# A change to a kernel

A Trainium2 kernel in raw Bass. Each change is traced through the code before it is run; then its result is given, and at the end why.

## The inputs

From the reference program:

~~~python
D_MODEL = 1024
BATCH = 1
SEQ = 1024
DEPTH = 1
DEC_BATCH = 8
DEC_SEQ = 1
PAST_LEN = 4096
PAGE_SIZE = 128
N_META = 16
SSD_HEADS = 8
SSD_HEAD_DIM = 64
SSD_WIDTH = SSD_HEADS * SSD_HEAD_DIM
SSD_GROUPS = 2
D_STATE = 64
CONV_W = 4
CONV_DIM = SSD_WIDTH + 2 * SSD_GROUPS * D_STATE
SSD_CHUNK = 128
MLA_HEADS = 8
QK_NOPE = 64
QK_ROPE = 32
QK_DIM = QK_NOPE + QK_ROPE
V_DIM = 64
MLA_WIDTH = MLA_HEADS * V_DIM
Q_LORA = 384
KV_LORA = 256
ROPE_THETA = 10000.0
Q_BLOCK = 128
ATTN_SCALE = QK_DIM ** -0.5
D_FF = -(-8 * D_MODEL // (3 * 256)) * 256
EPS = 1e-6
IN_COLS = SSD_WIDTH + CONV_DIM + SSD_HEADS + Q_LORA + KV_LORA + QK_ROPE
IN_SPLITS = (SSD_WIDTH, SSD_WIDTH + CONV_DIM, SSD_WIDTH + CONV_DIM + SSD_HEADS,
             SSD_WIDTH + CONV_DIM + SSD_HEADS + Q_LORA, IN_COLS - QK_ROPE)
kernel_name = 'hybrid_ssd_mla_meta_decoder_step'
~~~

The reference program's inputs, by name, type and shape:

~~~text
x_prompt: float32 [1, 1024, 1024]
x_sample: float32 [8, 1, 1024]
cache_kv_latent: float32 [1, 320, 128, 256]
cache_k_rope: float32 [1, 320, 128, 32]
state_conv: float32 [1, 8, 3, 768]
state_ssm: float32 [1, 8, 8, 64, 64]
page_table: int32 [8, 32]
meta_tokens: float32 [16, 1024]
attn_norm_g: float32 [1, 1024]
w_in: float32 [1, 1024, 1960]
conv_w: float32 [1, 4, 768]
conv_b: float32 [1, 768]
dt_bias: float32 [1, 8]
a_log: float32 [1, 8]
d_skip: float32 [1, 8]
ssd_norm_g: float32 [1, 512]
q_norm_g: float32 [1, 384]
w_uq: float32 [1, 384, 768]
kv_norm_g: float32 [1, 256]
w_ukv: float32 [1, 256, 1024]
q_head_g_nope: float32 [1, 64]
q_head_g_rope: float32 [1, 16]
k_head_g_nope: float32 [1, 64]
k_head_g_rope: float32 [1, 16]
mla_out_g: float32 [1, 512]
w_out: float32 [1, 1024, 1024]
ffn_norm_g: float32 [1, 1024]
w_gate: float32 [1, 1024, 2816]
w_up: float32 [1, 1024, 2816]
w_down: float32 [1, 2816, 1024]
~~~

## The kernel

This version passes the check below. Parts that the changes do not touch are left out, as marked.

~~~python
import math
from contextlib import ExitStack
import concourse.bass as bass
from concourse import mybir
F32 = mybir.dt.float32
F32R = mybir.dt.float32r
I32 = mybir.dt.int32
ALU = mybir.AluOpType
ACT = mybir.ActivationFunctionType
AXX = mybir.AxisListType.X
RMAX = bass.bass_isa.ReduceOp.max
ds = bass.ds
P = 128
# ... lines 14 to 23 left out
SW = SH * SP_
CONV = SW + 2 * SG * SN
CT = CONV // P
H, NOPE, ROPE, VD = 8, 64, 32, 64
HALF = ROPE // 2
QK = NOPE + ROPE
QL, KL = 384, 256
# ... lines 31 to 37 left out
SCALE = QK ** -0.5
NEG = -1e30
KM = (SW + H * VD) // P
# ... lines 41 to 66 left out
    shape.insert(axis, n)
    return ap.unsqueeze(axis).to_broadcast(shape)
# ... lines 69 to 74 stand in the diff
    def sem(name):
        sems.append(nc.alloc_semaphore("t_" + name))
        return sems[-1]
    ps = ctx.enter_context(nc.psum_tensor("t_ps", [P, 8, 512], F32))
    w_in = regions.wide.views()("t_w_in", [P, KD, IN])
    stout, rawl = sb("stout", [P, 2, P]), sb("rawl", [3, CONV])
    ys, lat, kr, v = sb("ys", [P, SW]), sb("lat", [P, KL]), sb("kr", [P, ROPE]), sb("v", [P, SW])
    qT, kT = sb("qT", [QK, H, P]), sb("kT", [QK, H, P])
    assert nc.sbuf_base <= regions.wide.base + 4 * (2 * H * T + KD * (SEQ + NS))
    w_uq = sb("w_uq", [P, QL // P, H * QK])
    w_ukv = sb("w_ukv", [P, KL // P, H * (NOPE + VD)])
# ... lines 86 to 91 left out
    gqk = sb("gqk", [QK, 1])
    gk = sb("gk", [QK, 1])
# ... lines 94 to 115 left out
    conv = sb("conv", [P, CT, P])
    ex = sb("ex", [P, CT, P])
# ... lines 118 to 132 left out
    clT = sb("clT", [P, 5, P])
    q = sb("q", [P, H, QK])
    qsq = sb("qsq", [P, H, QK])
    k = sb("k", [P, H, QK])
    ksq = sb("ksq", [P, H, NOPE])
    rp = sb("rp", [P, 4, H, HALF])
# ... lines 139 to 148 left out
    xbc_ready0 xbc_ready1 xbc_copied0 xbc_copied1 z_ready z_copied dq_ready dq_copied kv_ready kv_copied
    halo_done conv_done conv_exp conv_silu z_exp z_silu dt_in dt_exp dt_w dt_ln dt_done ud_ready
    cl_squared cl_rstd cl_normed clT_ready0 clT_ready1 clT_copied0 clT_copied1
    xs_ready bT_ready xs_copied bn_copied acs_ready acs_copied bc_ready bc_taken cb_ready cb_taken
    seg_done seg_exp last_exp decay_in decay_exp cz_ready att_ready xdt_ready xw_ready dx_ready
    yd_ready yo_ready st_ready yd_taken yo_taken st_taken state_done
    q_ready kvu_ready q_copied kn_squared v_copied kn_taken kr_done kr_squared q_roped q_squared qk_sums qk_rstd
    q_normed k_normed qT_ready0 qT_ready1 kT_ready0 kT_ready1 qT_copied0 qT_copied1 kT_copied0 kT_copied1
    y_done y_squared y_rstd y_normed
    sconv_ready sconv_copied rawn_ready rawn_copied rawl_ready rawl_copied stout_ready stout_copied""".split()
    S = {n: sem(n) for n in names}
# ... lines 160 to 166 left out
    def out(ins, name):
        ins.then_inc(S[name], 1)
    def rows(t):
        return ODD if isinstance(t, int) and t == 0 else P
    def after(eng, name, n):
        if not (isinstance(n, int) and n <= 0):
            eng.wait_ge(S[name], n)
# ... lines 174 to 178 left out
    def _(sp):
# ... lines 180 to 191 left out
        def store(t):
# ... lines 193 to 198 left out
            for lo, hi, at, prompt in pieces:
                dst = a["kv_latent_prompt"][0, 0, ds(at, hi - lo), :] if prompt else a["kv_latent_sample"][0, :, 0, :]
                sp.dma_start(dst, lat[lo:hi, :]).then_inc(stored["lat"], 16)
# ... lines 202 to 234 left out
        for dst, name in ((gqk, "q"), (gk, "k")):
            load_small(dst[0:NOPE, :], a[name + "_head_g_nope"].rearrange("o d -> d o"))
            for j in range(2):
                load_small(dst[NOPE + j * HALF:NOPE + (j + 1) * HALF, :], a[name + "_head_g_rope"].rearrange("o d -> d o"))
        sp.dma_start(w_uq[:, :, :], a["w_uq"][0].rearrange("(k p) n -> p k n", p=P)).then_inc(up_weights, 16)
# ... lines 240 to 281 left out
    def _(pool):
# ... lines 283 to 285 left out
        def norm_x(t):
            R = rows(t)
            after(pool, "x_squared", t + 1)
# ... lines 289 to 306 left out
        def rope(dst, src, tmp, t, R, heads):
            c, sn = cs_now[0:R, 0:HALF], cs_now[0:R, HALF:2 * HALF]
            if heads:
                c, sn = bc(c, H, 1), bc(sn, H, 1)
                x1, x2, d1, d2 = src[:, :, 0:HALF], src[:, :, HALF:ROPE], dst[:, :, 0:HALF], dst[:, :, HALF:ROPE]
            else:
                x1, x2, d1, d2 = src[:, 0:HALF], src[:, HALF:ROPE], dst[:, 0:HALF], dst[:, HALF:ROPE]
            pool.tensor_tensor(out=tmp[0], in0=x1, in1=c, op=ALU.mult)
            pool.tensor_tensor(out=tmp[1], in0=x2, in1=sn, op=ALU.mult)
            pool.tensor_tensor(out=tmp[2], in0=x1, in1=sn, op=ALU.mult)
# ... lines 317 to 323 stand in the diff
            out(rstd(stc[0:R, 2:4], stc[0:R, 0:2]), "cl_rstd")
            pool.wait_ge(S["conv_silu"], t + 1)
            out(pool.tensor_tensor(out=cz[:, :, 0:R], in0=bc(conv[:, CT - 1, 0:R], SG, 1), in1=gmask[:, :, 0:R],
                                   op=ALU.mult), "cz_ready")
            pool_steps(pool, pool.tensor_copy(cs_now[:, :], cs[:, ds(t, 1), :].rearrange("p o d -> p (o d)")))
            free(pool, "kr", t)
            pool.wait_ge(S["kv_copied"], t + 1)
            out(rope(kr[0:R, :], kv[p][0:R, KL:N_KV], [krt[0:R, j, :] for j in range(4)], t, R, False), "kr_done")
            pool.wait_ge(S["dt_done"], t + 1)
            out(pool.tensor_tensor(out=ud[0:C, :, 0:C], in0=bc(upper[0:C, 0:C], SH, 1),
                                   in1=bc(dts[0:C, DTA, :], C, 2), op=ALU.mult), "ud_ready")
# ... lines 335 to 340 stand in the diff
                                   in1=bc(dts[0:C, DEC, :], SP_, 2), op=ALU.mult), "xw_ready")
            pool.wait_ge(S["seg_exp"], t + 1)
            pool.wait_ge(S["cb_taken"], t + 1)
            for g in range(SG):
                ins = pool.tensor_tensor(out=seg[0:C, 4 * g:4 * g + 4, 0:C], in0=seg[0:C, 4 * g:4 * g + 4, 0:C],
                                         in1=bc(cbm[0:C, g, 0:C], 4, 1), op=ALU.mult)
# ... lines 347 to 354 stand in the diff
                                                in1=stq[0:R, 4 * H:4 * H + 1].to_broadcast([R, H]), op=ALU.add))
            out(rstd(stq[0:R, 2 * H:4 * H], stq[0:R, 0:2 * H]), "qk_rstd")
            pool.wait_ge(S["qk_rstd"], t + 1)
            out(pool.tensor_tensor(out=q[0:R, :, :], in0=q[0:R, :, :], in1=bc(stq[0:R, 2 * H:3 * H], QK, 2),
                                   op=ALU.mult), "q_normed")
            out(pool.tensor_tensor(out=k[0:R, :, NOPE:QK], in0=bc(kr[0:R, :], H, 1),
# ... lines 361 to 374 stand in the diff
        act.dma_start(attn_g[:, :], a["attn_norm_g"].rearrange("o (k p) -> p (o k)", p=P)).then_inc(gain_loaded, 16)
        def copy(dst, src, name):
            out(act.activation(dst, src, ACT.Copy), name)
        def square_x(t, c, p):
            R = rows(t)
# ... lines 380 to 383 left out
            after(act, "x_normed", t)
            out(act.activation(junk[0:R, :], x[p][0:R, :], ACT.Square, scale=D ** -0.5,
                               accum_out=stx[0:R, 0:1]), "x_squared")
        def copy_xT(t):
            R = rows(t)
            after(act, "kv_ready", t)
            for j in range(2):
                act.wait_ge(S[f"xT_ready{j}"], t + 1)
                copy(xT[:, 4 * j:4 * j + 4, 0:R], ps[:, j, 0:4 * R].rearrange("p (k r) -> p k r", r=R), f"xT_copied{j}")
        def copy_xbc(t, p):
            R = rows(t)
            after(act, "halo_done", t)
            act.wait_ge(S["xbc_ready0"], t + 1)
            copy(raw[p][:, 0:4, 3:3 + R], ps[:, 2, 0:4 * R].rearrange("p (k r) -> p k r", r=R), "xbc_copied0")
            act.wait_ge(S["xbc_ready1"], t + 1)
            copy(raw[p][:, 4:6, 3:3 + R], ps[:, 3, 0:2 * R].rearrange("p (k r) -> p k r", r=R), "xbc_copied1")
            act.wait_ge(S["z_ready"], t + 1)
            after(act, "y_done", t - 1)
            copy(z[p][0:R, :], ps[0:R, 0, :], "z_copied")
        def copy_rest(t, p):
            R = rows(t)
            act.wait_ge(S["dq_ready"], t + 1)
            copy(dq[p][0:R, :], ps[0:R, 1, 0:N_DQ], "dq_copied")
            act.wait_ge(S["kv_ready"], t + 1)
            copy(kv[p][0:R, :], ps[0:R, 2, 0:N_KV], "kv_copied")
        def exp_conv(t):
            R = rows(t)
            act.wait_ge(S["conv_done"], t + 1)
            out(act.activation(ex[:, :, 0:R], conv[:, :, 0:R], ACT.Exp, scale=-1.0), "conv_exp")
# ... lines 413 to 419 left out
        copy(rawn[:, 4 * P:], ps[32:32 + ODD, 5, 0:2 * P], "rawn_copied")
        act.wait_ge(S["z_ready"], 1)
        copy(z[0][0:ODD, :], ps[64:64 + ODD, 0, :], "z_copied")
        act.wait_ge(S["dq_ready"], 1)
        copy(dq[0][0:ODD, :], ps[96:96 + ODD, 1, 0:N_DQ], "dq_copied")
        act.wait_ge(S["kv_ready"], 1)
        copy(kv[0][0:ODD, :], ps[32:32 + ODD, 2, 0:N_KV], "kv_copied")
        act.wait_ge(S["sconv_ready"], 1)
        copy(sT[:, :, :], ps[:, 3, 0:CT * N_TAPS].rearrange("p (c r) -> p c r", c=CT), "sconv_copied")
        act.wait_ge(S["xbc_ready0"], 1)
        copy(raw[0][:, 0:4, 3:3 + ODD], ps[:, 6, 0:4 * ODD].rearrange("p (k r) -> p k r", r=ODD), "xbc_copied0")
# ... lines 431 to 436 stand in the diff
            act.wait_ge(S["dt_in"], t + 1)
# ... lines 438 to 445 left out
            if after_it:
# ... lines 447 to 456 stand in the diff
            act.activation(dts[0:C, EACS, :], ps[0:C, 7, 0:SH], ACT.Exp)
            copy(dts[0:C, ACS, :], ps[0:C, 7, 0:SH], "acs_copied")
            act.wait_ge(S["bc_ready"], t + 1)
            last = ps[:, 6:8, 0:4 * C].rearrange("p b (h i) -> p b h i", i=C)[:, :, :, C - 1]
            out(act.activation(dts[:, DLAST, :].rearrange("p (b h) -> p b h", b=2), last, ACT.Exp), "last_exp")
            act.wait_ge(S["decay_in"], t + 1)
            out(act.activation(dts[0:C, DEC, :], dts[0:C, DIN, :], ACT.Exp), "decay_exp")
            act.wait_ge(S["seg_done"], t + 1)
            out(act.activation(seg[0:C, :, 0:C], seg[0:C, :, 0:C], ACT.Exp), "seg_exp")
            if ahead:
                square_x(t + 2, c + 1, p)
# ... lines 468 to 477 stand in the diff
            copy(v[0:R, :].rearrange("p (b h d) -> p b h d", b=2, d=VD), up[:, :, :, NOPE:NOPE + VD], "v_copied")
            act.wait_ge(S["kr_done"], t + 1)
            out(act.activation(junk_kr[0:R, :], kr[0:R, :], ACT.Square, scale=QK ** -0.5,
                               accum_out=stq[0:R, 4 * H:4 * H + 1]), "kr_squared")
            act.wait_ge(S["q_roped"], t + 1)
            out(act.activation(qsq[0:R, :, :], q[0:R, :, :], ACT.Square, scale=QK ** -0.5), "q_squared")
            if ahead:
# ... lines 485 to 492 left out
            for j, b in ((0, 5), (1, 4)):
                act.wait_ge(S[f"kT_ready{j}"], t + 1)
                copy(kT[:, 4 * j:4 * j + 4, 0:R], ps[0:QK, b, 0:4 * R].rearrange("p (h r) -> p h r", r=R), f"kT_copied{j}")
        exp_conv(0)
        iteration(0, 0, 0, True, True)
        act.wait_ge(stored["odd"], 16 * N_ODD_STORES)
        with act.Fori(0, 3) as i:
            act_steps.begin(i, ACT_TWO)
            iteration(i * 2 + 1, i, 1, True, True)
            iteration(i * 2 + 2, i + 1, 0, True, True)
            act_steps.end(3)
        iteration(7, 3, 1, False, True)
        iteration(8, 4, 0, False, False)
        act.wait_ge(S["rawl_ready"], 1)
        act.activation(rawl[:, 0:4 * P], ps[0:3, 6, :], ACT.Copy)
        copy(rawl[:, 4 * P:], ps[0:3, 7, 0:2 * P], "rawl_copied")
        act.wait_ge(S["stout_ready"], 1)
        copy(stout[:, :, :], ps[:, 5, 0:2 * P].rearrange("p (b n) -> p b n", b=2), "stout_copied")
    @block.vector
    def _(dve):
        def add_one_reciprocal(ap):
            dve_steps(dve, dve.tensor_scalar(ap, ap, 1.0, None, ALU.add))
            dve_steps(dve, dve.reciprocal(ap, ap))
        def norm_x(t, p):
            R = rows(t)
# ... lines 518 to 529 left out
        def convolve(t, p):
            R = rows(t)
# ... lines 532 to 536 left out
            dve.wait_ge(S["xbc_copied1"], t + 1)
            for kk in range(4):
                for j in range(CT):
# ... lines 540 to 543 left out
                    for lo, hi, src in parts:
                        o = conv[:, j, lo:hi]
# ... lines 546 to 550 left out
                if kk < 3:
                    dve_steps(dve, ins)
# ... lines 553 to 558 stand in the diff
            C = META if odd else P
            dve.wait_ge(S["dq_copied"], t + 1)
            out(dve.tensor_tensor(out=dts[0:R, V, :], in0=dq[p][0:R, 0:SH], in1=dt_b[0:R, :], op=ALU.add), "dt_in")
            dve.wait_ge(S["dt_exp"], t + 1)
# ... lines 563 to 576 stand in the diff
            dve_steps(dve, dve.tensor_scalar(dts[0:R, V, :], dts[0:R, V, :], 0.0, None, ALU.max))
            dve_steps(dve, dve.tensor_tensor(out=dts[0:R, DT, :], in0=dts[0:R, V, :], in1=dts[0:R, LN, :], op=ALU.add))
# ... lines 579 to 583 left out
            dve.wait_ge(S["last_exp"], t + 1)
# ... lines 585 to 590 left out
            out(ins, "seg_done")
            dve.wait_ge(S["cb_ready"], t + 1)
            out(dve.tensor_tensor(out=cbm[0:C, :, 0:C], in0=ps[0:C, 5, 2 * P:2 * P + 2 * C].rearrange("p (g i) -> p g i", g=SG),
                                  in1=bc(upper[0:C, 0:C], SG, 1), op=ALU.mult), "cb_taken")
            dve.wait_ge(S["z_exp"], t + 1)
            add_one_reciprocal(zex[0:R, :])
            out(dve.tensor_tensor(out=z[p][0:R, :], in0=z[p][0:R, :], in1=zex[0:R, :], op=ALU.mult), "z_silu")
            if ahead:
                norm_x(t + 2, p)
            if after_it:
# ... lines 601 to 613 left out
            dve_steps(dve, dve.tensor_tensor(out=y[0:C, :], in0=y[0:C, :], in1=dx[0:C, :], op=ALU.add))
            out(dve.tensor_tensor(out=y[0:C, :], in0=y[0:C, :], in1=z[p][0:C, :], op=ALU.mult), "y_done")
# ... lines 616 to 622 stand in the diff
            dve.wait_ge(S["last_exp"], t + 1)
            half = [slice(0, SN), slice(SN, P)]
# ... lines 625 to 633 left out
            for j, b in ((0, 7), (1, 6)):
                dve.wait_ge(S[f"qT_ready{j}"], t + 1)
                out(dve.tensor_scalar(qT[:, 4 * j:4 * j + 4, 0:R], ps[0:QK, b, 0:4 * R].rearrange("p (h r) -> p h r", r=R),
# ... lines 637 to 647 left out
        for kd in range(QL // P):
            ins = dve.tensor_scalar(w_uq[:, kd, :], w_uq[:, kd, :], qn_g[:, kd:kd + 1], None, ALU.mult)
        out(ins, "up_folded")
        dve_steps(dve, dve.tensor_tensor(out=gqk[:, :], in0=gqk[:, :], in1=gk[:, :], op=ALU.mult))
        iteration(0, 0, True, True)
        dve.wait_ge(stored["odd"], 16 * N_ODD_STORES)
        with dve.Fori(0, 3) as i:
            dve_steps.begin(i, DVE_TWO)
            iteration(i * 2 + 1, 1, True, True)
            iteration(i * 2 + 2, 0, True, True)
            dve_steps.end(3)
        iteration(7, 1, False, True)
        iteration(8, 0, False, False)
    @block.tensor
    def _(pe):
        def product(dst, lhsT, rhs, name):
            for n, (l, r) in enumerate(zip(lhsT, rhs)):
                ins = pe.matmul(dst, l, r, start=(n == 0), stop=(n == len(lhsT) - 1))
            if name:
                out(ins, name)
        def turn(dst, srcs, name):
            for d, src in zip(dst, srcs):
                ins = pe.transpose(d, src, ident[0:src.shape[0], 0:src.shape[0]])
            out(ins, name)
        def turn_x(t, p):
            R = rows(t)
            pe.wait_ge(S["x_normed"], t + 1)
            for j, before in ((0, "z_copied"), (1, "dq_copied")):
                after(pe, before, t)
                turn([ps[:, j, n * R:(n + 1) * R] for n in range(4)],
                     [x[p][0:R, kd * P:(kd + 1) * P] for kd in range(4 * j, 4 * j + 4)], f"xT_ready{j}")
        def project_xbc(t, j, cts, before):
            R = rows(t)
            pe.wait_ge(S["xT_copied0"], t + 1)
            pe.wait_ge(S["xT_copied1"], t + 1)
            after(pe, before, t)
            for n, ct in enumerate(cts):
                product(ps[:, 2 + j, n * R:(n + 1) * R],
                        [w_in[:, kd, C_XBC + ct * P:C_XBC + (ct + 1) * P] for kd in range(KD)],
                        [xT[:, kd, 0:R] for kd in range(KD)], f"xbc_ready{j}" if ct == cts[-1] else None)
        def project_x(t):
            project_xbc(t, 0, range(0, 4), "kv_copied")
        def project_bcz(t):
            R = rows(t)
            project_xbc(t, 1, range(4, 6), "xbc_copied1")
            product(ps[0:R, 0, :], [xT[:, kd, 0:R] for kd in range(KD)], [w_in[:, kd, 0:SW] for kd in range(KD)], "z_ready")
        def project_rest(t):
            R = rows(t)
            for b, lo, n, name in ((1, C_DT, N_DQ, "dq_ready"), (2, C_KV, N_KV, "kv_ready")):
                if b == 2:
# ... lines 698 to 703 stand in the diff
            if after_it:
                project_bcz(t + 1)
            pe.wait_ge(S["cl_normed"], t + 1)
# ... lines 707 to 718 stand in the diff
            product(ps[0:C, 7, 0:SH], [upper[0:C, 0:C]], [dts[0:C, DTA, :]], "acs_ready")
            pe.wait_ge(S["ud_ready"], t + 1)
# ... lines 721 to 723 left out
            for b in range(2):
                product(ps[:, 6 + b, 0:4 * C], [ones[0:C, :]], [ud[0:C, 4 * b:4 * b + 4, 0:C]], "bc_ready" if b else None)
            pe.wait_ge(S["cz_ready"], t + 1)
            pe.wait_ge(S["bn_copied"], t + 1)
            product(ps[0:C, 5, 2 * P:2 * P + 2 * C], [conv[:, 4, 0:C]], [cz[:, :, 0:C]], "cb_ready")
            if after_it:
# ... lines 730 to 746 stand in the diff
            pe.wait_ge(S["att_ready"], t + 1)
            pe.wait_ge(S["q_copied"], t + 1)
            for h in range(SH):
# ... lines 750 to 755 stand in the diff
                project_x(t + 2)
            pe.wait_ge(S["xw_ready"], t + 1)
            pe.wait_ge(S["yd_taken"], t + 1)
            product(ps[:, 4, :], [bn[0:C, 0:P]], [xw[0:C, :]], "st_ready")
# ... lines 760 to 765 stand in the diff
            pe.wait_ge(S["k_normed"], t + 1)
            for j, b, before in ((0, 5, "yo_taken"), (1, 4, "state_done")):
                pe.wait_ge(S[before], t + 1)
                turn([ps[0:QK, b, n * R:(n + 1) * R] for n in range(4)],
# ... lines 770 to 783 left out
        turn([ps[:, 3, n * N_TAPS:(n + 1) * N_TAPS] for n in range(CT)],
             [sconv[:, n * P:(n + 1) * P] for n in range(CT)], "sconv_ready")
        pe.wait_ge(S["rawn_copied"], 1)
        turn([ps[:, 6, n * ODD:(n + 1) * ODD] for n in range(4)], [rawn[:, n * P:(n + 1) * P] for n in range(4)], "xbc_ready0")
        turn([ps[:, 7, n * ODD:(n + 1) * ODD] for n in range(2)], [rawn[:, n * P:(n + 1) * P] for n in range(4, CT)],
             "xbc_ready1")
        pe.wait_ge(S["xbc_copied1"], 1)
# ... lines 791 to 793 left out
        iteration(0, 0, True, True)
        with pe.Fori(0, 3) as i:
            iteration(i * 2 + 1, 1, True, True)
            iteration(i * 2 + 2, 0, True, True)
        iteration(7, 1, False, True)
        iteration(8, 0, False, False)
        pe.wait_ge(S["qT_copied1"], NT + 1)
        turn([ps[0:3, 6 + n // 4, n % 4 * P:(n % 4 + 1) * P] for n in range(CT)],
             [raw[0][:, n, P:P + 3] for n in range(CT)], "rawl_ready")
        pe.wait_ge(S["kT_copied0"], NT + 1)
        turn([ps[:, 5, n * P:(n + 1) * P] for n in range(2)], [state[:, n * P:(n + 1) * P] for n in range(2)], "stout_ready")
# ... lines 805 to 809 left out
class Regions:
# ... lines 811 to 817 left out
    def add(self, nc, ctx):
        self.n_hi = self.arena(ctx, "n_hi", KD * (SEQ + NS))
        self.w_hi = self.arena(ctx, "w_hi", KM * D)
        self.rows = self.arena(ctx, "rows", 2 * KD * P)
# ... lines 822 to 836 left out
class QkvLoads:
    EARLY = 4
    def __init__(self, nc, ctx, s, regions):
        self.s = s
        self.q, self.k = regions.n_lo.views()("a_q", [QK, H, T]), regions.w_lo.views()("a_k", [QK, H, T])
        size = 4 * (NT + 1) * H * VD
        self.v = nc.alloc_sbuf_tensor_at("a_v", [P, NT + 1, H * VD], F32, offset=nc.sbuf_top // 32 * 32 - size)
        sem = lambda name: ctx.enter_context(nc.semaphore(name))
        self.loaded = [sem(f"a_loaded{t}") for t in range(5)]
        self.stored = {n: sem("t_stored_" + n) for n in "ys lat kr qT kT v".split()}
# ... lines 847 to 858 left out
class OutWeights:
    def __init__(self, nc, ctx, regions):
# ... lines 861 to 863 left out
        rows = regions.rows.views()
        self.ys = [rows(f"m_ys{i}", [P, SW]) for i in range(2)]
        self.at = [rows(f"m_at{i}", [P, H * VD]) for i in range(2)]
# ... lines 867 to 871 left out
        R, row, att_row = (NS, T, SEQ) if t == 0 else (P, (t - 1) * P + META, (t - 1) * P)
# ... lines 873 to 883 left out
class Pages:
    def __init__(self, nc, ctx, a, s, regions):
# ... lines 886 to 891 left out
        self.wk = sb("wk", [P, 2, H * NOPE])
        self.ident = sb("ident", [P, P])
        self.qn = sb("qn", [NOPE, H, NS])
# ... lines 895 to 897 left out
    def load_ids_and_weights(self, sp):
        sp.dma_start(self.ids[:, :], self.a["page_table"].rearrange("b n -> (b n)").unsqueeze(0)).then_inc(self.ids_loaded, 16)
        ukv = self.a["w_ukv"][0].rearrange("(c p) (h x) -> p c h x", p=P, x=NOPE + VD)
        for c in range(2):
            sp.dma_start(by_head(self.wk[:, c, :], NOPE), ukv[:, c, :, 0:NOPE]).then_inc(self.w_loaded, 16)
        sp.dma_start(self.qn[:, :, :], self.s["qT"][:, 0:NOPE, T:TOK].rearrange("h d b -> d h b")).then_inc(self.w_loaded, 16)
        for j in range(GP):
            sp.dma_start(self.qr[j * ROPE:(j + 1) * ROPE, :, :],
                         self.s["qT"][:, NOPE:QK, T:TOK].rearrange("h d b -> d h b")).then_inc(self.w_loaded, 16)
# ... lines 907 to 916 left out
def attention_block(nc, s, pages, regions, qkv):
# ... lines 918 to 944 left out
    ps = ctx.enter_context(nc.psum_tensor("a_ps", [P, 8, 512], F32))
# ... lines 946 to 949 left out
    at_rows = regions.rows.views()
# ... lines 951 to 956 left out
    att = sb("att", [P, NT, H * VD])
    atail = sb("atail", [P, H // HT, VD])
# ... lines 959 to 997 left out
    def _(sp):
# ... lines 999 to 1007 left out
        for name in ("lat", "kr"):
            sp.wait_ge(qkv.stored[name], 16 * (NT + 2))
        pages.load(sp, 1, 1)
        def store_heads(t, h0, h1):
            lo = META if t == 0 else 0
            cols = slice(h0 * VD, h1 * VD)
            sp.dma_start(s["att"][t * P + lo - META:(t + 1) * P - META, cols], att[lo:P, t, cols]).then_inc(att_stored, 16)
        def store_tail(u):
            sp.wait_ge(att_done, outputs(tails[u]))
            for j in range(HT):
                h = u * HT + j
                sp.dma_start(s["att"][SEQ - META:SEQ, h * VD:(h + 1) * VD],
# ... lines 1020 to 1047 left out
    def _(dve):
# ... lines 1049 to 1075 left out
        def finish(j):
# ... lines 1077 to 1080 left out
            cols = slice(heads[0] * VD, (heads[-1] + 1) * VD)
            dve.tensor_tensor(out=by_head(att[:, t, cols], VD), in0=by_head(ps[:, BACK_BANK, 0:len(heads) * VD], VD),
                              in1=bc(l, VD, 2), op=ALU.mult).then_inc(att_done, 1)
        def finish_tail(n):
# ... lines 1085 to 1088 left out
            dve.tensor_scalar(atail[:, u, :], ps[:, O_BANK, 0:VD], l, None, ALU.mult).then_inc(att_done, 1)
# ... lines 1090 to 1135 left out
    def _(pe):
# ... lines 1137 to 1162 left out
        def turn(n):
            pe.wait_ge(exp_done, n + 1)
            for g in range(2):
                if n >= 1:
                    pe.wait_ge(copied[g], first_turns(n) - 1 if g == 0 else n)
                if not is_tail(n):
                    t = units[n][0]
                    cols = [(i * (t + 1) + b) * P for i, h, b in blocks_of(n)[g]]
                else:
                    cols = [(g * 4 + b) * P for b in range(4)]
                for c, lo in enumerate(cols):
                    ins = pe.transpose(ps[:, 6 + g, c * P:(c + 1) * P], prob[n % 2][:, lo:lo + P], ident[:, :])
                ins.then_inc(turned[g], 1)
        def values(j):
# ... lines 1177 to 1181 left out
            for w in range(len(heads_of(j)) // 2):
# ... lines 1183 to 1190 left out
                for b in range(t + 1):
                    for i, h in enumerate(pair):
                        n, g, c = blocks[h][b]
                        pe.wait_ge(copied[g], first_turns(n) if g == 0 else n + 1)
                        for lo in range(0, VD, QT):
                            ins = pe.matmul(ps[i * VD + lo:i * VD + lo + QT, O_BANK, w * P:(w + 1) * P],
                                            v[:, qkv.slot(b), h * VD + lo:h * VD + lo + QT], pt[g][pt_slot(n)][:, c, :],
# ... lines 1198 to 1206 left out
        def tail_values(n):
            u = tails.index(n)
            pe.wait_ge(oT_copied, sum(job[-1] < n for job in jobs))
            def weigh(b, w, src):
                for i in range(HT):
                    h = u * HT + i
                    ins = pe.matmul(ps[i * QT:(i + 1) * QT, O_BANK, 0:VD], src[0:w, i * QT:(i + 1) * QT],
                                    v[0:w, qkv.slot(b), h * VD:(h + 1) * VD], start=(b == 0), stop=(b == NT))
# ... lines 1215 to 1225 left out
        for n in range(K + BACK):
            if 2 <= n < K + 2:
                turn(n - 2)
# ... lines 1229 to 1238 left out
class Decode:
    def __init__(self, nc, ctx, a, s, pages, regions):
# ... lines 1241 to 1253 left out
        self.wv = tail("s_b_wv", [P, 2, H * VD])
        self.q1, self.k1 = tail("s_b_q1", [NS, H, QK]), tail("s_b_k1", [NS, H, QK])
        self.gq, self.gk = tail("s_b_gq", [NS, QK]), tail("s_b_gk", [NS, QK])
        self.v1, self.oup = tail("s_b_v1", [NS, H * VD]), tail("s_b_oup", [NS, H * VD])
# ... lines 1258 to 1266 left out
        self.S = {n: sem(n) for n in names}
        self.pool_steps, self.dve_steps = Steps(sem("pool_steps"), "samples pool"), Steps(sem("dve_steps"), "samples dve")
    def out(self, ins, name):
        ins.then_inc(self.S[name], 1)
# ... lines 1271 to 1274 left out
    def load_new(self, sp):
        a, s = self.a, self.s
        ukv = a["w_ukv"][0].rearrange("(c p) (h x) -> p c h x", p=P, x=NOPE + VD)
        for c in range(2):
            sp.dma_start(self.wv[:, c, :].rearrange("p (h x) -> p h x", x=VD), ukv[:, c, :, NOPE:]).then_inc(self.new_loaded, 16)
# ... lines 1280 to 1282 left out
        for dst, n in ((self.gq, "q"), (self.gk, "k")):
            sp.dma_start(dst[:, 0:NOPE], a[n + "_head_g_nope"].to_broadcast([NS, NOPE])).then_inc(self.new_loaded, 16)
            for j in range(2):
                sp.dma_start(dst[:, NOPE + j * HALF:NOPE + (j + 1) * HALF],
# ... lines 1287 to 1319 left out
        S, ps, ssq, sraw, rs, steps = self.S, self.ps, self.ssq[p], self.sraw[p], self.rs, self.dve_steps
# ... lines 1321 to 1359 left out
    def merge(self, dve):
        S, steps, row = self.S, self.dve_steps, lambda i: self.mg[:, i, :]
# ... lines 1362 to 1371 left out
        dve.tensor_tensor(out=by_head(self.v1[:, :], VD), in0=by_head(self.v1[:, :], VD), in1=bc(row(self.ER), VD, 2), op=ALU.mult)
        dve.wait_ge(S["up_ready"], 1)
        steps(dve, dve.tensor_tensor(out=by_head(self.oup[:, :], VD), in0=by_head(self.ps[0:NS, 7, :], VD),
                                     in1=bc(row(self.AR), VD, 2), op=ALU.mult))
# ... lines 1376 to 1402 left out
    def up(self, pe):
        pe.wait_ge(self.new_loaded, 16 * self.N_NEW)
        pe.wait_ge(self.S["oT_copied"], NS + 1)
        for h in range(H):
            for c in range(2):
                ins = pe.matmul(self.ps[0:NS, 7, h * VD:(h + 1) * VD], self.oLT[:, c, h, :], self.wv[:, c, h * VD:(h + 1) * VD],
                                start=(c == 0), stop=(c == 1))
        self.out(ins, "up_ready")
def samples_block(nc, a, s, pages, regions, weights, d):
# ... lines 1412 to 1416 left out
    ps = d.ps
# ... lines 1418 to 1423 left out
    wk_hi = sb("wk_hi", [P, 2, H * NOPE], F32R)
    wk_lo = sb("wk_lo", [P, 2, H * NOPE], F32R)
    wkT = regions.rows.views()("s_b_wkT", [NOPE, H, 2, P])
    qabs = sb("qabs", [P, 2 + GP, NS, HP])
    qab = [sb(f"qab{i}", [P, 2 + GP, HP]) for i in range(2)]
    ksq = [sb(f"ksq{i}", [P, H * NOPE]) for i in range(2)]
# ... lines 1430 to 1442 left out
    S, pool_steps, dve_steps = d.S, d.pool_steps, d.dve_steps
# ... lines 1444 to 1446 left out
    def after(eng, name, n):
        if not (isinstance(n, int) and n <= 0):
            eng.wait_ge(S[name], n)
    @block.sync
    def _(sp):
        ukv = a["w_ukv"][0].rearrange("(c p) (h x) -> p c h x", p=P, x=NOPE + VD)
# ... lines 1453 to 1489 left out
    def _(act):
        act.wait_ge(w_loaded, 16 * N_W)
        out(act.activation(wk_hi[:, :, :], wk[:, :, :], ACT.Copy), "wk_hi_done")
        for j in (0, 2):
            act.wait_ge(S["wkT_ready"], j + 1)
            out(act.activation(wkT[:, 2 * j:2 * j + 2, :, :].rearrange("p h c l -> p (h c l)"), ps[0:NOPE, 4 + j, :], ACT.Copy), "wkT_copied")
        HIGH_AFTER = {(6, 1): 2, (7, 1): 5}
        def high_parts(b, g):
            gg = d.group_of(b, g)
            after(act, "sum_done", gg - 1)
# ... lines 1500 to 1503 left out
        def slot(b, p, g, ahead, behind):
            gg = d.group_of(b, g)
            if ahead:
# ... lines 1507 to 1509 left out
            for j in range(GP):
# ... lines 1511 to 1514 left out
                out(act.activation(ksq[j % 2][:, :], ps[:, 3 + j % 2, :], ACT.Square, scale=QK ** -0.5), "sq_done")
# ... lines 1516 to 1553 left out
    def _(pool):
        def rope_squares(b, p):
            for g in range(NG):
                pool.wait_ge(lat_loaded[p][g], (b - p + 2) * (GP * 16))
            after(pool, "krs_done", b)
# ... lines 1559 to 1566 left out
        def slot(b, p, g, ahead, behind):
            if ahead:
# ... lines 1569 to 1624 left out
    def _(dve):
# ... lines 1626 to 1635 left out
        def take_query(b, p):
            after(dve, "sc_ready", (b - 1) * NG)
            out(dve.tensor_scalar(qab[p][:, :, :], qabs[:, :, ds(b, 1), :].rearrange("p c o h -> p c (o h)"),
                                  1.0, None, ALU.mult), "qab_ready")
        def rope_sums(b):
            dve.wait_ge(S["krsq_done"], b + 1)
            dve_steps(dve, dve.tensor_reduce(d.krs[:, :], krsq[:, :, :], AXX, ALU.add))
            out(dve.tensor_scalar(d.krs[:, :], d.krs[:, :], 1.0 / QK, EPS, ALU.mult, ALU.add), "krs_done")
        def slot(b, p, g, ahead, behind):
            gg = d.group_of(b, g)
            if ahead:
# ... lines 1647 to 1650 left out
            for j in range(GP):
                dve.wait_ge(S["sq_done"], gg * GP + j + 1)
                out(dve.tensor_reduce(ssq[p][:, GP * g + j, :], by_head(ksq[j % 2][:, :], NOPE), AXX, ALU.add), "red_done")
# ... lines 1654 to 1663 left out
        for j in (1, 3):
            dve.wait_ge(S["wkT_ready"], j + 1)
            out(dve.tensor_copy(wkT[:, 2 * j:2 * j + 2, :, :].rearrange("p h c l -> p (h c l)"), ps[0:NOPE, 4 + j, :]), "wkT_copied")
# ... lines 1667 to 1707 left out
    def _(pe):
        pe.wait_ge(w_loaded, 16 * N_W)
        for j in range(4):
            for n in range(4):
                h, c = 2 * j + n // 2, n % 2
                ins = pe.transpose(ps[0:NOPE, 4 + j, n * P:(n + 1) * P], wk[:, c, h * NOPE:(h + 1) * NOPE], pages.ident[:, :])
            out(ins, "wkT_ready")
        def turn(b, p, g):
            gg = d.group_of(b, g)
            pe.wait_ge(lat_loaded[p][g], (b - p + 2) * (GP * 16))
            page = lambda j, lo, hi: latn[p][:, GP * g + j, lo:hi]
            for bank in range(2):
                after(pe, "l_done", 2 * gg + bank - 1)
                for c in range(2):
                    for j in range(2):
                        at = (c * 2 + j) * P
                        ins = pe.transpose(ps[:, bank, at:at + P], page(2 * bank + j, c * P, (c + 1) * P), pages.ident[:, :])
                out(ins, "t_ready")
            after(pe, "tc_copied", gg)
            out(pe.transpose(ps[:, 2, 0:P], krn[p][:, GP * g:GP * (g + 1), :].rearrange("p j d -> p (j d)"), pages.ident[:, :]), "tc_ready")
        def slot(b, p, g, ahead, behind):
            gg = d.group_of(b, g)
            if ahead:
                nb, ng = following(b, g)
                turn(nb, p if ng else 1 - p, ng)
# ... lines 1733 to 1750 left out
            after(pe, "sc_copied", gg)
# ... lines 1752 to 1768 left out
        turn(0, 0, 0)
# ... lines 1770 to 1787 left out
class UpWeights:
    def __init__(self, nc, ctx, regions):
# ... lines 1790 to 1792 left out
        self.raw = regions.rows.views()("gu_raw", [P, 2, KD, P])
# ... lines 1794 to 1807 left out
def mixing_block(nc, a, s, h, nT_hi, nT_lo, up, regions, weights, d):
# ... lines 1809 to 1811 left out
    ps = d.ps
    AW = H * VD
# ... lines 1814 to 1818 left out
    at_halves = up.halves.views()
# ... lines 1820 to 1828 left out
    S = {x: sem(x) for x in names}
    pool_steps, dve_steps = Steps(sem("pool_steps"), "mixing pool"), Steps(sem("dve_steps"), "mixing dve")
    block = ctx.enter_context(nc.Block())
    def out(ins, name):
        ins.then_inc(S[name], 1)
    def after(eng, name, count):
        if count > 0:
            eng.wait_ge(S[name], count)
    def tile(i):
        return i + 1 if i < LAST else 0
    def rows(i):
        return NS if i == LAST else P
# ... lines 1841 to 1843 left out
    def _(sp):
# ... lines 1845 to 1857 left out
        up.load(sp, a, 0)
    @block.gpsimd
    def _(pool):
# ... lines 1861 to 1863 left out
        def att_rstd(i):
            pool.wait_ge(S["at_squared"], i + 1)
            out(rstd(st_at[i % 2], rows(i)), "at_rstd")
        def low_parts(i):
            R = rows(i)
# ... lines 1869 to 1877 left out
        for i in range(NT + 1):
# ... lines 1879 to 1882 left out
            if i < LAST:
                pool.wait_ge(S["h_squared"], i + 1)
                out(rstd(st[i % 2], rows(i)), "h_rstd")
        up.low(pool, 0, 0, 0)
    @block.scalar
    def _(act):
# ... lines 1889 to 1906 left out
        for i in range(NT + 1):
# ... lines 1908 to 1918 left out
            if i == LAST:
                act.wait_ge(up.loaded, 32)
# ... lines 1921 to 2069 left out
def ffn_block(nc, a, ps, h, nT_hi, nT_lo, up, regions):
# ... lines 2071 to 2097 left out
    S = {x: sem(x) for x in names}
    dve_steps, pool_steps = Steps(sem("dve_steps"), "ffn dve"), Steps(sem("pool_steps"), "ffn pool")
    block = ctx.enter_context(nc.Block())
    def out(ins, name):
        ins.then_inc(S[name], 1)
# ... lines 2103 to 2114 left out
    def _(sp):
        def load_up(f):
            col = f * P if known(f) else sp.snap(f * P)
            sp.wait_ge(up.lo_done, f * 2)
# ... lines 2119 to 2258 left out
    def _(pe):
        def hidden(f, fi):
            for c in range(NC):
# ... lines 2262 to 2272 left out
                for j, name in enumerate(("gate_ready", "up_ready")):
                    if c == 0:
                        pe.wait_ge(up.lo_done, f * 2 + j + 1)
# ... lines 2276 to 2315 left out
def program(nc, a):
# ... lines 2317 to 2322 left out
    with nc.allow_non_contiguous_dma(reason="small vectors into columns"):
        with ExitStack() as kept, ExitStack() as both:
# ... lines 2325 to 2336 left out
            up = UpWeights(nc, kept, regions)
# ... lines 2338 to 2373 left out
~~~

## The check

Each version is built for the chip and then run in the instruction-level simulator with its race detector on. The run must end, and the outputs must be finite and agree with the reference within bounds. A version can fail by a data race, a semaphore race, a deadlock, NaN or inf, wrong values, a read of memory that it has not written, or a refusal by the build. The simulator fills memory that was never written with NaN and refuses most reads of bytes that still belong to an earlier tile.

## Change 1, to the kernel above

~~~diff
--- before.py
+++ after.py
@@ -69,6 +69,7 @@
 def by_head(ap, width):
     return ap.rearrange("p (h d) -> p h d", d=width)
 def tiles_block(nc, a, s, regions, loads):
+    Q_BANK, U_BANK = {True: 4, False: 0}, {True: 6, False: 2}
     ctx = ExitStack()
     sb = lambda name, shape: ctx.enter_context(nc.sbuf_tensor("t_" + name, shape, F32))
     sems = []
@@ -317,7 +318,11 @@
             pool_steps(pool, pool.tensor_tensor(out=tmp[3], in0=x2, in1=c, op=ALU.mult))
             pool.tensor_tensor(out=d1, in0=tmp[0], in1=tmp[1], op=ALU.subtract)
             return pool.tensor_tensor(out=d2, in0=tmp[2], in1=tmp[3], op=ALU.add)
-        def iteration(t, p, ahead):
+        def rope_q(t):
+            R = rows(t)
+            pool.wait_ge(S["q_copied"], t + 1)
+            out(rope(q[0:R, :, NOPE:QK], q[0:R, :, NOPE:QK], [rp[0:R, j, :, :] for j in range(4)], t, R, True), "q_roped")
+        def iteration(t, p, ahead, after_it):
             R = rows(t)
             C = META if R == ODD else P
             pool.wait_ge(S["cl_squared"], t + 1)
@@ -335,6 +340,8 @@
             pool.wait_ge(S["xs_copied"], t + 1)
             out(pool.tensor_tensor(out=by_head(dx[0:C, :], SP_), in0=by_head(xs[0:C, :], SP_),
                                    in1=bc(d_skip[0:C, :], SP_, 2), op=ALU.mult), "dx_ready")
+            if not after_it:
+                rope_q(t)
             pool.wait_ge(S["decay_exp"], t + 1)
             pool.wait_ge(S["xdt_ready"], t + 1)
             out(pool.tensor_tensor(out=by_head(xw[0:C, :], SP_), in0=by_head(xdt[0:C, :], SP_),
@@ -347,8 +354,8 @@
             out(ins, "att_ready")
             if ahead:
                 norm_x(t + 2)
-            pool.wait_ge(S["q_copied"], t + 1)
-            out(rope(q[0:R, :, NOPE:QK], q[0:R, :, NOPE:QK], [rp[0:R, j, :, :] for j in range(4)], t, R, True), "q_roped")
+            if after_it:
+                rope_q(t)
             pool.wait_ge(S["qk_sums"], t + 1)
             pool.wait_ge(S["kr_squared"], t + 1)
             pool_steps(pool, pool.tensor_tensor(out=stq[0:R, H:2 * H], in0=stq[0:R, H:2 * H],
@@ -361,14 +368,14 @@
                                    in1=bc(stq[0:R, 3 * H:4 * H], ROPE, 2), op=ALU.mult), "k_normed")
             pool.wait_ge(S["y_squared"], t + 1)
             out(rstd(sty[0:C, 2:4], sty[0:C, 0:2]), "y_rstd")
-        iteration(0, 0, True)
+        iteration(0, 0, True, True)
         with pool.Fori(0, 3) as i:
             pool_steps.begin(i, POOL_TWO)
-            iteration(i * 2 + 1, 1, True)
-            iteration(i * 2 + 2, 0, True)
+            iteration(i * 2 + 1, 1, True, True)
+            iteration(i * 2 + 2, 0, True, True)
             pool_steps.end(3)
-        iteration(7, 1, False)
-        iteration(8, 0, False)
+        iteration(7, 1, False, True)
+        iteration(8, 0, False, False)
     @block.scalar
     def _(act):
         act.preload_act_table_set("natural_log_exp_and_others")
@@ -431,6 +438,11 @@
         act.wait_ge(S["xbc_ready1"], 1)
         copy(raw[0][:, 4:6, 3:3 + ODD], ps[:, 7, 0:2 * ODD].rearrange("p (k r) -> p k r", r=ODD), "xbc_copied1")
         copy_xT(1)
+        def copy_q(t, after_it):
+            R = rows(t)
+            b = Q_BANK[after_it]
+            act.wait_ge(S["q_ready"], t + 1)
+            copy(q[0:R, :, :].rearrange("p (b h) d -> p b (h d)", b=2), ps[0:R, b:b + 2, 0:4 * QK], "q_copied")
         def iteration(t, c, p, ahead, after_it):
             R = rows(t)
             C = META if R == ODD else P
@@ -447,10 +459,15 @@
                 copy_xbc(t + 1, 1 - p)
             act.wait_ge(S["clT_ready0"], t + 1)
             copy(clT[:, 0:4, 0:R], ps[:, 4, 0:4 * R].rearrange("p (k r) -> p k r", r=R), "clT_copied0")
+            if not after_it:
+                act.wait_ge(S["clT_ready1"], t + 1)
+                copy(clT[:, 4, 0:R], ps[:, 5, 0:R], "clT_copied1")
+                copy_q(t, after_it)
             act.wait_ge(S["xs_ready"], t + 1)
             copy(xs[0:R, :], ps[0:R, 6, :], "xs_copied")
             act.wait_ge(S["bT_ready"], t + 1)
-            copy(clT[:, 4, 0:R], ps[:, 5, 0:R], "clT_copied1")
+            if after_it:
+                copy(clT[:, 4, 0:R], ps[:, 5, 0:R], "clT_copied1")
             nb = 2 if R == ODD else 1
             copy(bn[0:R, 0:nb * P], ps[0:R, 5, P:(1 + nb) * P], "bn_copied")
             act.wait_ge(S["acs_ready"], t + 1)
@@ -468,10 +485,10 @@
             if after_it:
                 copy_rest(t + 1, 1 - p)
                 exp_conv(t + 1)
-            act.wait_ge(S["q_ready"], t + 1)
-            copy(q[0:R, :, :].rearrange("p (b h) d -> p b (h d)", b=2), ps[0:R, 4:6, 0:4 * QK], "q_copied")
+            if after_it:
+                copy_q(t, after_it)
             act.wait_ge(S["kvu_ready"], t + 1)
-            up = ps[0:R, 6:8, :].rearrange("p b (h d) -> p b h d", d=NOPE + VD)
+            up = ps[0:R, U_BANK[after_it]:U_BANK[after_it] + 2, :].rearrange("p b (h d) -> p b h d", d=NOPE + VD)
             out(act.activation(ksq[0:R, :, :].rearrange("p (b h) d -> p b h d", b=2), up[:, :, :, 0:NOPE],
                                ACT.Square, scale=QK ** -0.5), "kn_squared")
             free(act, "v", t)
@@ -553,6 +570,11 @@
             out(ins, "conv_done")
             if odd:
                 out(dve.tensor_copy(raw[0][:, :, P:P + 3], raw[0][:, :, META:META + 3]), "halo_done")
+        def silu(t):
+            R = rows(t)
+            dve.wait_ge(S["conv_exp"], t + 1)
+            add_one_reciprocal(ex[:, :, 0:R])
+            out(dve.tensor_tensor(out=conv[:, :, 0:R], in0=conv[:, :, 0:R], in1=ex[:, :, 0:R], op=ALU.mult), "conv_silu")
         def iteration(t, p, ahead, after_it):
             R = rows(t)
             odd = R == ODD
@@ -563,14 +585,15 @@
             dve_steps(dve, dve.tensor_scalar(dts[0:R, W, :], dts[0:R, U, :], 1.0, None, ALU.add))
             out(dve.scalar_tensor_tensor(out=dts[0:R, W1, :], in0=dts[0:R, W, :], scalar=-1.0, in1=dts[0:R, U, :],
                                          op0=ALU.add, op1=ALU.subtract), "dt_w")
-            dve.wait_ge(S["conv_exp"], t + 1)
-            add_one_reciprocal(ex[:, :, 0:R])
-            out(dve.tensor_tensor(out=conv[:, :, 0:R], in0=conv[:, :, 0:R], in1=ex[:, :, 0:R], op=ALU.mult), "conv_silu")
+            if after_it:
+                silu(t)
             dve.wait_ge(S["cl_rstd"], t + 1)
             free(dve, "lat", t)
             dve.tensor_scalar(cq[0:R, :], dq[p][0:R, SH:N_DQ], stc[0:R, 2:3], None, ALU.mult)
             out(dve.scalar_tensor_tensor(out=lat[0:R, :], in0=kv[p][0:R, 0:KL], scalar=stc[0:R, 3:4], in1=kvn_g[0:R, :],
                                          op0=ALU.mult, op1=ALU.mult), "cl_normed")
+            if not after_it:
+                silu(t)
             dve.wait_ge(S["dt_ln"], t + 1)
             dve.wait_ge(S["dt_w"], t + 1)
             dve.tensor_tensor(out=dts[0:R, LN, :], in0=dts[0:R, LN, :], in1=dts[0:R, W1, :], op=ALU.subtract)
@@ -616,7 +639,8 @@
             dve.wait_ge(S["qk_rstd"], t + 1)
             dve.wait_ge(S["v_copied"], t + 1)
             out(dve.tensor_tensor(out=k[0:R, :, 0:NOPE].rearrange("p (b h) d -> p b h d", b=2),
-                                  in0=ps[0:R, 6:8, :].rearrange("p b (h d) -> p b h d", d=NOPE + VD)[:, :, :, 0:NOPE],
+                                  in0=ps[0:R, U_BANK[after_it]:U_BANK[after_it] + 2, :].rearrange(
+                                      "p b (h d) -> p b h d", d=NOPE + VD)[:, :, :, 0:NOPE],
                                   in1=bc(stq[0:R, 3 * H:4 * H].rearrange("p (b h) -> p b h", b=2), NOPE, 3),
                                   op=ALU.mult), "kn_taken")
             dve.wait_ge(S["st_ready"], t + 1)
@@ -698,6 +722,11 @@
                     pe.wait_ge(S["xbc_copied0"], t + 1)
                 product(ps[0:R, b, 0:n], [xT[:, kd, 0:R] for kd in range(KD)],
                         [w_in[:, kd, lo:lo + n] for kd in range(KD)], name)
+        def queries(t, after_it):
+            R, w = rows(t), 4 * QK
+            for b in range(2):
+                product(ps[0:R, Q_BANK[after_it] + b, 0:w], [clT[:, n, 0:R] for n in range(3)],
+                        [w_uq[:, n, b * w:(b + 1) * w] for n in range(3)], "q_ready" if b else None)
         def iteration(t, p, ahead, after_it):
             R = rows(t)
             C = META if R == ODD else P
@@ -707,12 +736,20 @@
             after(pe, "kT_copied1", t)
             turn([ps[:, 4, n * R:(n + 1) * R] for n in range(4)],
                  [cq[0:R, n * P:(n + 1) * P] for n in range(3)] + [lat[0:R, 0:P]], "clT_ready0")
+            if not after_it:
+                after(pe, "kT_copied0", t)
+                turn([ps[:, 5, 0:R]], [lat[0:R, P:2 * P]], "clT_ready1")
+                pe.wait_ge(S["clT_copied0"], t + 1)
+                pe.wait_ge(S["z_copied"], t + 1)
+                pe.wait_ge(S["dq_copied"], t + 1)
+                queries(t, after_it)
             pe.wait_ge(S["conv_silu"], t + 1)
             after(pe, "qT_copied1", t)
             turn([ps[0:R, 6, n * P:(n + 1) * P] for n in range(4)], [conv[:, n, 0:R] for n in range(4)], "xs_ready")
             nb = 2 if R == ODD else 1
-            after(pe, "kT_copied0", t)
-            turn([ps[:, 5, 0:R]], [lat[0:R, P:2 * P]], "clT_ready1")
+            if after_it:
+                after(pe, "kT_copied0", t)
+                turn([ps[:, 5, 0:R]], [lat[0:R, P:2 * P]], "clT_ready1")
             turn([ps[0:R, 5, (1 + n) * P:(2 + n) * P] for n in range(nb)], [conv[:, 4 + n, 0:R] for n in range(nb)], "bT_ready")
             pe.wait_ge(S["dt_done"], t + 1)
             after(pe, "qT_copied0", t)
@@ -730,17 +767,20 @@
                 project_rest(t + 1)
             pe.wait_ge(S["clT_copied0"], t + 1)
             pe.wait_ge(S["clT_copied1"], t + 1)
-            pe.wait_ge(S["cb_taken"], t + 1)
+            if after_it:
+                pe.wait_ge(S["cb_taken"], t + 1)
             if R == ODD:
                 pe.wait_ge(S["up_folded"], 1)
+            if after_it:
+                queries(t, after_it)
+                pe.wait_ge(S["seg_done"], t + 1)
+                pe.wait_ge(S["last_exp"], t + 1)
+            else:
+                pe.wait_ge(S["kv_copied"], t + 1)
+                pe.wait_ge(S["xbc_copied0"], t + 1)
+                pe.wait_ge(S["xbc_copied1"], t + 1)
             for b in range(2):
-                w = 4 * QK
-                product(ps[0:R, 4 + b, 0:w], [clT[:, n, 0:R] for n in range(3)],
-                        [w_uq[:, n, b * w:(b + 1) * w] for n in range(3)], "q_ready" if b else None)
-            pe.wait_ge(S["seg_done"], t + 1)
-            pe.wait_ge(S["last_exp"], t + 1)
-            for b in range(2):
-                product(ps[0:R, 6 + b, :], [clT[:, 3 + n, 0:R] for n in range(2)],
+                product(ps[0:R, U_BANK[after_it] + b, :], [clT[:, 3 + n, 0:R] for n in range(2)],
                         [w_ukv[:, n, b * 512:(b + 1) * 512] for n in range(2)], "kvu_ready" if b else None)
             if ahead:
                 turn_x(t + 2, p)
@@ -750,6 +790,8 @@
                 product(ps[0:C, 4, h * SP_:(h + 1) * SP_], [seg[0:C, h, 0:C]], [xdt[0:C, h * SP_:(h + 1) * SP_]],
                         "yd_ready" if h == SH - 1 else None)
             after(pe, "state_done", t)
+            if not after_it:
+                pe.wait_ge(S["cb_taken"], t + 1)
             for g in range(SG):
                 product(ps[0:C, 5, 256 * g:256 * (g + 1)], [cz[:, g, 0:C]], [state[:, :]], "yo_ready" if g else None)
             if ahead:
@@ -760,6 +802,9 @@
             pe.wait_ge(S["q_normed"], t + 1)
             pe.wait_ge(S["kn_taken"], t + 1)
             pe.wait_ge(S["v_copied"], t + 1)
+            if not after_it:
+                pe.wait_ge(S["seg_done"], t + 1)
+                pe.wait_ge(S["last_exp"], t + 1)
             for j, b in ((0, 7), (1, 6)):
                 turn([ps[0:QK, b, n * R:(n + 1) * R] for n in range(4)],
                      [q[0:R, 4 * j + n, :] for n in range(4)], f"qT_ready{j}")
~~~

### Trace

1. Hunks in order.
   - `Q_BANK`/`U_BANK`: banks 4,5 and 6,7 when `after_it`, otherwise 0,1 and 2,3.
   - Pool: `rope_q` becomes a function. In the last iteration it runs after `dx_ready`; `after_it` is passed through.
   - Act: adds `copy_q`. In the last iteration `clT_copied1` and `q_copied` come before `xs_ready`, with a new wait on `clT_ready1`. `up` reads `U_BANK`.
   - DVE: `silu` moves behind `cl_normed` in the last iteration; `kn_taken` reads `U_BANK`.
   - PE: in the last iteration `clT_ready1` (bank 5) and the queries (banks 0,1) come before `conv_silu`. kvu goes to banks 2,3. The waits on `cb_taken`, `seg_done` and `last_exp` move later.
   - Only iteration(8, 0, False, False) changes order.

2. Iterations 0 to 7. With `after_it` True, pool runs `rope_q` after `norm_x`, act reads `ps[0:R, 4:6]`, and PE waits on `cb_taken`, runs queries, then waits on `seg_done` and `last_exp`. This is the old order line by line. At t=0 `up_folded` still stands before `queries`. The middle trip (t=3, 4) makes the same number of step increments per two tiles, so `POOL_TWO` and `DVE_TWO` keep their meaning.

3. Does anything in t=8 wait for ever?
   - PE: `cl_normed` >= 9, `kT_copied1` >= 8, `clT_ready0`, `kT_copied0` >= 8, `clT_ready1`, then `clT_copied0`, `z_copied` and `dq_copied` >= 9.
   - `z_copied` is 1 from the odd tile, and iteration t adds the one for t+1, so iteration 7 makes it 9. `dq_copied`, `kv_copied` and `xbc_copied0/1` count the same way.
   - Act gives `clT_copied0`, waits on `clT_ready1` >= 9 (already issued by PE) and then on `q_ready` >= 9, which needs only `clT_copied0` and older events.
   - Pool's `rope_q` waits on `q_copied`, which act gives before `xs_copied`, and pool has already taken `xs_copied`. `xdt_ready` on DVE needs nothing printed from `q_roped`.
   - DVE's `silu` now follows `cl_rstd`. Pool gives `cl_rstd` before its wait on `conv_silu`, so no cycle forms there.
   - Lines 438 to 445, 579 to 583 and 585 to 590 are left out and not guessed at. No cycle is visible.

4. Are banks 0,1 free for the queries? Their last contents are z of tile 8 in bank 0 and dq in bank 1. The transposed x was copied before those were projected. `z_copied` 9 and `dq_copied` 9 are both waited for. No `turn_x` or projection follows, because `ahead` and `after_it` are False. Each output is 384 fp32 columns, inside one bank, and `start` is set on the first of three matmuls.

5. Are banks 2,3 free for kvu? Bank 2 held xbc0 and then kv; bank 3 held xbc1. The waits on `kv_copied`, `xbc_copied0` and `xbc_copied1` at 9 precede `product(ps[0:R, U_BANK[after_it] + b, :]`. Each width is 512. Act's squares and `v_copied` read them after `kvu_ready`, and DVE waits on `v_copied` before `kn_taken`, so the two readers stay apart.

6. Is q safe to overwrite early? Old q was read by PE's qT transposes of tile 7. Matmuls complete in program order, and `q_ready` 9 comes from a later one. Pool's use of q in tile 7 precedes `q_normed`, which those transposes waited for. The new q is roped after `q_copied`, and `q_squared` still waits on `q_roped`. `cs_now` for tile 8 is written before the `kr` rope, earlier on pool.

7. Is clT safe? Act writes clT[:, 0:4] and clT[:, 4] for tile 8 after taking `q_ready` 8 and `kvu_ready` 8, so the reads of tile 7 are over. The early queries read n = 0..2, covered by `clT_copied0`; kvu reads 3 and 4, covered by the wait on `clT_copied1`.

8. The moved waits. yd in bank 4 needs clT's copy done, which `clT_copied0` gives. yo in bank 5 needs cbm read, which the new `cb_taken` wait gives. The qT transposes into 7 and 6 need the decay banks read; `seg_done` and `last_exp` now stand before them. kT in 5 and 4 keeps `yo_taken` and `state_done`. These close.

9. Bank 5 between `clT_ready1` and `bT_ready`. Formerly PE wrote both `ps[:, 5, 0:R]` and `ps[0:R, 5, P:2P]` before act read either, since act copied clT[:, 4] only after `act.wait_ge(S["bT_ready"], t + 1)`. Now at t=8 act reads bank 5 with `copy(clT[:, 4, 0:R], ps[:, 5, 0:R], "clT_copied1")` after `clT_ready1` alone. Which PE wait holds the later `turn([ps[0:R, 5, (1 + n) * P:...` until that read ends?
   - `clT_copied0` 9: act's preceding copy, so it says nothing of the next one.
   - `z_copied` 9, `dq_copied` 9: act, iteration 7.
   - `conv_silu` 9: DVE, resting on `conv_exp` 9 (act, iteration 7), `dt_exp` and `cl_rstd`. `cl_rstd` leads to `cl_normed`, which PE needed before it wrote clT at all, so these precede the copy.
   - `qT_copied1` 8: DVE, iteration 7.
   
   PE's first wait that covers the read is `bn_copied`, after the bT transpose. All PE lines from `clT_ready1` to the bT turn are printed, and none waits on `clT_copied1` or `q_copied`.

10. Does it matter, with the bytes disjoint (columns 0..127 read, 128..255 written)? The Trainium skill's PSUM page says a TensorE write and a ScalarE read in one bank and quadrant at once collide even at disjoint columns, and that guarding must be by bank × quadrant, not by address. Both accesses span all four quadrants. By duration, act's copy is short while PE first runs six query matmuls and four xs transposes, so an overlap in time is unlikely. Yet durations are no ordering: act may lag after `clT_copied0` and nothing holds PE. A detector working from semaphore order sees an unordered pair; one that looks only at simultaneous access might see none.

11. Semaphores: each new wait is on a count raised by one engine in order (`clT_ready1` by PE; `clT_copied0`, `z_copied`, `dq_copied`, `kv_copied` and `xbc_copied0/1` by act). No mixed increments appear.

12. Weighing: buffers, counts, operands and the moved waits for banks 0 to 4 and 6, 7 hold. The one open place is bank 5 at t=8: act's read for `clT_copied1` against PE's bT transpose, ordered by nothing printed. The values would be right in the simulator, so the forecast is a reported PSUM bank conflict, with a pass left possible if disjoint bytes or actual times satisfy the detector.

Verdict before the run: it fails with a data race (chance of passing: 36 in 100).

### Result

The version failed with a data race.

~~~text
PsumBankConflict: PSUM bank conflict (core 0): PE WRITE(t_ps) and the earlier Activation READ(t_ps) both use PSUM bank 5, partitions 0-31, and nothing orders them: the earlier instruction is Activation instruction #286 and engine PE is only synchronized with Activation instructions through #285.
Prior Instruction I-994 : ACT Activation wait:S[t_clT_ready1]>=9 out=[dt.float32@t_clT_set+512:[[640, 128], [1, 128]]] in=[dt.float32@t_ps_set+2560:[[4096, 128], [1, 128]], 0, 1, 0] func=ActivationFunctionType.Copy  update:S[t_clT_copied1]++1
Current Instruction I-2500 :  PE Matmult out=[dt.float32@t_ps_set+2688:[[4096, 128], [1, 128]]] in=[dt.float32@t_ident_set:[[128, 128], [1, 128]], dt.float32@t_conv_set+512:[[768, 128], [1, 128]]] start_tensor_calc=True stop_tensor_calc=True is_transpose=True tile_size=(128, 128) tile_position=(0, 0)  update:S[t_bT_ready]++1
~~~

## Trying a fix

Step 9 found this: I-994 (`clT_ready1` >= 9, instruction #286) is Activation's read of bank 5, and I-2500 is PE's `bT_ready` transpose, synchronized only through #285, `clT_copied0`. The repair must supply a PE wait on `clT_copied1`; directly before that transpose, it leaves earlier turns unheld.

~~~diff
--- before.py
+++ after.py
@@ -751,4 +751,6 @@
                 after(pe, "kT_copied0", t)
                 turn([ps[:, 5, 0:R]], [lat[0:R, P:2 * P]], "clT_ready1")
+            if not after_it:
+                pe.wait_ge(S["clT_copied1"], t + 1)
             turn([ps[0:R, 5, (1 + n) * P:(2 + n) * P] for n in range(nb)], [conv[:, 4 + n, 0:R] for n in range(nb)], "bT_ready")
             pe.wait_ge(S["dt_done"], t + 1)
~~~

`clT_copied1` reaches 9 when the bank 5 read completes, so the transpose is ordered after it. Activation gives that count needing only `clT_ready1`, which PE has already issued, so the wait closes no cycle; iterations 0 to 7 are untouched. The printed accesses to the other banks appear guarded by their moved waits. The remaining risk is a hidden second conflict through a left-out line, judged small. Chance of passing: 90 in 100.

The patched version passed the check.

The run confirms that a PE wait on `clT_copied1` before the bT transpose removes the reported conflict and that no deadlock or second fault shows in the simulator; the patched version was not run on a chip. The patch cures the fault. At t=8 the bT transpose, and the PE work behind it, now wait for that copy. This wait is not the only possible repair, as "must supply" suggests: a wait on `q_copied` at 9, which act gives after `clT_copied1`, would order the pair too. The same wait before the xs turn would also order the pair, but would hold more of PE's work.

## Why change 1 failed

The rule that decides is in the Trainium skill's PSUM page: guard by bank × quadrant, not by address. By that page a TensorE write and a ScalarE read that overlap in time there raise `PSUM_COLLISION`, and the read mostly returns wrong data, so a run on the chip can go wrong. Before the change, act's copy stood behind `act.wait_ge(S["bT_ready"], t + 1)`, after both PE writes.

The trace in hindsight. The forecast was right, and by the real cause: step 9 found the missing order and step 10 the bank rule.

One wording in step 8 is false: "yo in bank 5 needs cbm read". `cbm` is the SBUF output; what `cb_taken` protects is DVE's read of the cb product in `ps` bank 5. Step 9's "before it wrote clT at all" is inexact in the same way: PE writes the transposes to PSUM banks 4 and 5, and act writes `clT`.

Step 9's "first wait that covers the read is `bn_copied`" rests on lines 721 to 723, which are left out; it is only the first printed one. Step 3's deadlock finding also leaves unseen act and DVE lines open; the patched version settles it in the simulator. Step 10's doubt about the detector is settled: it goes by semaphore order and reports disjoint columns of one bank.

To carry over. When a PSUM read is moved ahead of a later PE write to the same bank and quadrant, list every wait PE makes between the write that feeds the read and the later write, and check that one covers that very read, directly or through another engine, disjoint columns included; a wait on the engine's preceding copy does not.
